# A change to a kernel

A Trainium2 kernel in raw Bass. Each change is traced through the code before it is run; then its result is given, and at the end why.

## The inputs

From the reference program:

~~~python
D_MODEL = 1024
BATCH = 1
SEQ = 256
DEPTH = 1
CHUNK = 64
N_META = 16
SB_BLOCK = 128
HEAD_DIM = 64
SB_HEADS = D_MODEL // 128
RW_HEADS = D_MODEL // 128
C_SB = SB_HEADS * HEAD_DIM
C_RW = RW_HEADS * HEAD_DIM
W_LORA = 64
A_LORA = 64
V_LORA = 32
G_LORA = 160
RW_COLS = 3 * C_RW + W_LORA + A_LORA + G_LORA
IN_COLS = 3 * C_SB + RW_COLS + 2 * D_MODEL
FFN_HIDDEN = ((8 * D_MODEL // 3 + 255) // 256) * 256
RMS_EPS = 1e-6
GN_EPS = 64e-5
GDN_HEADS = 4
GDN_DK = 128
GDN_DV = 128
HG_HEADS = 4
HG_DK = 128
HG_DV = 128
GDN_QK = GDN_HEADS * GDN_DK
GDN_V = GDN_HEADS * GDN_DV
HG_K = HG_HEADS * HG_DK
HG_V = HG_HEADS * HG_DV
D_MIX = GDN_V + HG_V
D_IN = 2 * GDN_QK + 2 * GDN_V + 2 * GDN_HEADS + 2 * HG_K + 2 * HG_V
CONV_K = 4
N_EXPERTS = 64
N_GROUPS = 8
TOPK_GROUPS = 4
TOP_K = 8
D_EXPERT = 256
D_SHARED = 256
ROUTE_SCALE = 2.5
MOE_BLOCK = 128
EPS = 1e-6
_drawn_inputs = setup_inputs
def setup_inputs(seed=0):
    out = dict(first_inputs(seed))
    for name, value in second_inputs(seed + 1).items():
        if name != "x":
            out[name + "_2"] = value
    return out
def setup_inputs(seed=0):
    import zlib
    import numpy as np
    out = dict(_drawn_inputs(seed))
    spreads = {}
    factors = {'ln_x_b': 2.996,
     'norm1_w_2': 4.291,
     'gdn_norm_w_2': 24.953,
     'hg_lb_2': 6.467,
     'hg_norm_w_2': 20.785,
     'final_norm_w_2': 8.74,
     'w_up': 2.712,
     'a0': 3.073,
     'norm2_w_2': 8.0,
     'router_bias_2': 6.68}
    for name, (base, spread) in spreads.items():
        noise = np.random.default_rng([zlib.crc32(name.encode()), seed]).standard_normal(out[name].shape)
        drawn = base * np.exp(spread * noise) if base else spread * noise
        out[name] = __import__('jax').numpy.asarray(drawn.astype(out[name].dtype))
    for name, factor in factors.items():
        out[name] = (out[name] * factor).astype(out[name].dtype)
    return out
~~~

## The kernel

This version passes the check below. Parts that the changes do not touch are left out, as marked.

~~~python
import numpy as np
import concourse.bass as bass
from concourse import mybir
from contextlib import ExitStack, nullcontext
F32 = mybir.dt.float32
F32R = mybir.dt.float32r
ALU = mybir.AluOpType
ACT = mybir.ActivationFunctionType
AX = mybir.AxisListType
P = 128
D = 1024
KD = D // P
N_META, SEQ = 16, 256
# ... lines 14 to 22 left out
FT = FFN // P
T2 = SEQ
GH = 4
NE, FE = 64, 256
SLOT = 4096
RING = 3
PIECE = 2048
RAW = 6
# ... lines 31 to 35 left out
class Signal:
    def __init__(self, nc, ctx, name, after=None):
        self.name = name
        self.sem = ctx.enter_context(nc.semaphore(name)) if after is None else after.sem
        self.first = self.value = 0 if after is None else after.value
    def count(self, n):
        return self.first + n
    def on(self, instruction, by=1):
        instruction.then_inc(self.sem, by)
        self.value += by
        return self.value
class Memory:
    def __init__(self, tensor, at, end):
        self.tensor, self.at, self.end = tensor, at, end
    def take(self, *shape):
        n = int(np.prod(shape))
        view = self.view(self.at, *shape)
        self.at += n
        assert self.at <= self.end, (self.at, self.end)
        return view
# ... lines 56 to 77 left out
def build(nc, a, out):
    ctx = ExitStack()
    with ctx:
        KEPT = -(-nc.sbuf_base // 32) * 32
        kept = ctx.enter_context(nc.sbuf_tensor("kept", [P, CONSTS + KD * T1], F32))
        total = SBUF_FLOATS - CONSTS - KD * T1 - RING * SLOT
        ring_stack = ExitStack()
        ring = ring_stack.enter_context(nc.sbuf_tensor("weight_ring", [P, RING, SLOT], F32))
# ... lines 86 to 89 left out
        def place_at(name, shape, at, dt=F32R):
            assert at % 8 == 0 and at + int(np.prod(shape[1:])) <= total
            return nc.alloc_sbuf_tensor_at(name, shape, dt, offset=BASE + 4 * at)
        bank = [ctx.enter_context(nc.psum_tensor(f"bank{i}", [P, 512], F32)) for i in range(8)]
        mem = Memory(kept, 0, CONSTS)
        view = Memory(first_kept, 0, FIRST).view
        ident = mem.take(P)
# ... lines 97 to 111 left out
        AT_ROW_SEL = mem.at
# ... lines 113 to 115 left out
        mod = mem.take(6 * KD)
# ... lines 117 to 133 left out
        V, S, G, T = nc.vector, nc.scalar, nc.gpsimd, nc.tensor
# ... lines 135 to 159 left out
        for n in range(0, FT, 4):
            rows = min(4, FT - n)
# ... lines 162 to 173 left out
        slot_freed = {}
        issued = [0]
        def slot(n):
            rows, width, _ = plan[n]
            return ring[:, n % RING, 0:rows * width].rearrange("p (k c) -> p k c", k=rows)
        def load_slots(sp, upto):
            while issued[0] < min(upto, len(plan)):
                n = issued[0]
                if n >= RING:
                    done, by = slot_freed[n - RING]
                    sp.wait_ge(done.sem, by)
# ... lines 185 to 196 left out
        def project(sources, n, tiles, evacuate, first_slot, n_slots, parts, owner=lambda m: ("act", "dve")[m % 2], banks=8,
                    between={}, late={}, block=None, weights_first=False, together=1, rows_from=0):
            x_hi, x_lo, w_hi, w_lo = parts
# ... lines 200 to 214 left out
            def operands(part):
                kind, i = part
                if kind == "x":
                    rows = slice(first_row[i], first_row[i] + sources[i].shape[1])
                    return sources[i], x_hi[:, rows, :], x_lo[:, rows, :]
                s, c0, w, _ = tiles[i]
                rows = plan[s][0]
                return slot(s)[:, :, c0:c0 + w], w_hi[i % CUT][:, 0:rows, 0:w], w_lo[i % CUT][:, 0:rows, 0:w]
            with nc.Block() if block is None else nullcontext(block) as block:
# ... lines 224 to 250 left out
                def _(dve):
                    def rest_of(part):
                        dve.wait_ge(s_thi.sem, split_at[part])
                        src, hi, lo = operands(part)
                        s_tlo.on(V.tensor_tensor(lo, src, hi.bitcast(F32), ALU.subtract))
# ... lines 256 to 274 left out
                def _(pe):
                    if together > 1:
                        source = tiles[0][3]
                        group = [operands(("w", m)) for m in range(together)]
                        pe.wait_ge(s_tlo.sem, split_at["w", together - 1])
                        for k in range(KD):
                            pe.wait_ge(late[source].sem, late[source].count(k + 1))
# ... lines 282 to 290 left out
                    for m, (s, c0, w, source) in enumerate(tiles):
                        if together > 1 and m < together:
                            continue
                        pe.wait_ge(s_tlo.sem, max(split_at["w", m], split_at.get(("x", source), 0)))
                        if m >= banks:
                            done, by = emptied[m - banks]
                            pe.wait_ge(done.sem, by)
                        _, hi, lo = operands(("w", m))
                        rows, r0 = plan[s][0], 0 if source in late else first_row[source]
                        for k in range(rows):
                            if source in late and together == 1 and m == first_late[source]:
                                pe.wait_ge(late[source].sem, late[source].count(k + 1))
# ... lines 303 to 401 left out
        with nc.Block() as block:
# ... lines 403 to 456 left out
            def _(pool):
# ... lines 458 to 478 left out
                at = 0
# ... lines 480 to 588 left out
        slot_freed[SB_OUT] = s_side, SIDE.index(("part", KD - 1)) + 1
# ... lines 590 to 883 left out
        R = mi.take(CT, CH)
# ... lines 885 to 986 left out
        updates = [sum(2 if keep_t[k] else 1 for k in range(i + 1)) for i in range(len(todo))]
# ... lines 988 to 1184 left out
        gate_of = lambda m: side_gates[:, m, :] if m < KD else late_gates[:, m - KD, :]
# ... lines 1186 to 1191 left out
        AT_X = -(-FIRST // 8) * 8
        AT_FMEM = AT_X + 4 * KD * T2
        AT_HID = AT_FMEM + 12 * T2
        x_hi, x_lo = place_at("merge_x_hi", [P, 2 * KD, T2], AT_X), place_at("merge_x_lo", [P, 2 * KD, T2], AT_X + 2 * KD * T2)
# ... lines 1196 to 1253 left out
        def merge(engine, m, psum):
# ... lines 1255 to 1258 left out
            engine.wait_ge(s_mix.sem, s_mix.on(V.tensor_tensor(merged[:, j, :], psum, gate_of(KD + j), ALU.mult)))
# ... lines 1260 to 1371 left out
        xT = hT[:, :, N_META:T1]
# ... lines 1373 to 1585 left out
        LATE_GATE = W_IN2 + 6
# ... lines 1587 to 1590 left out
        def late_gate_steps(pe, count):
            for _ in range(count):
                t, k = next(late_steps)
                if k == 0:
                    await_slot(pe, LATE_GATE + t // 4)
# ... lines 1596 to 1868 left out
                dve.wait_ge(dve_s.sem, marks["cut"])
# ... lines 1870 to 1901 left out
                pool.wait_ge(dve_s.sem, marks["cut"])
# ... lines 1903 to 2032 left out
        with nc.Block() as block:
# ... lines 2034 to 2102 left out
            def _(dve):
                dve.wait_ge(pe_s.sem, pe_s.value)
                vt = vtok.rearrange("p (h c) t -> p h c t", c=2)
                dve.wait_ge(dve_s.sem, dve_s.on(V.tensor_tensor(RR, vt[:, :, 1, :], pair(bank[3]), ALU.subtract)))
# ... lines 2107 to 2232 left out
        with nc.Block() as block:
# ... lines 2234 to 2238 left out
            def _(dve):
# ... lines 2240 to 2258 left out
                def mask(t):
                    r = 0 if t is None else t - NEAR + 1
                    dve.wait_ge(s_a.sem, 1 if t is None else t + 3)
# ... lines 2262 to 2285 left out
                for j in range(P // B32):
                    rows = slice(B32 * j, B32 * j + B32)
# ... lines 2288 to 2412 left out
        take = lambda name, shape, dt: ctx.enter_context(nc.sbuf_tensor(name, shape, dt))
        STEPS = 16
        raw_w = take("raw_weights", [P, RAW, PIECE], F32)
        w_hi, w_lo = take("weights_hi", [P, 4, PIECE], F32R), take("weights_lo", [P, 4, PIECE], F32R)
        x_hi, x_lo = take("x_hi", [P, KD, T2], F32R), take("x_lo", [P, KD, T2], F32R)
# ... lines 2418 to 2427 left out
        rows_dram = nc.dram_tensor("rows_scratch", [NE, 2 * T2], F32, kind="Internal").ap()
        tokens_dram = nc.dram_tensor("tokens_scratch", [T2, D], F32, kind="Internal").ap()
        stream_dram = nc.dram_tensor("stream_scratch", [T2, D], F32, kind="Internal").ap()
        gate_dram = nc.dram_tensor("gate_scratch", [D], F32, kind="Internal").ap()
        stream_row = take("stream_rows", [P, D], F32)
        again = Memory(kept, 2 * P, 2928)
# ... lines 2434 to 2436 left out
        ht_p = again.take(2, P)
        count_row = again.take(P)
        slot_id, slot_id64 = again.take(1), again.take(1)
        sums_m, sums_p = again.take(2, 2), again.take(2, 2)
        key_col, rank_col, gate_sum = again.take(1), again.take(1), again.take(2)
        gb = Memory(kept, AT_ROW_SEL, AT_ROW_SEL + T2).take(T2)
        token_id = Memory(kept, AT_RESET, AT_RESET + T2).take(T2)
        by_row = xg.rearrange("p j (r k) -> p j r k", k=KD)
        piece_at = lambda r: Memory(raw_w[:, r, :], 0, PIECE)
        pg_t = piece_at(3).take(2, T2)
        row_out = piece_at(3).view(2 * T2, 2 * T2)
        hB = piece_at(4).take(KD, T2)
        mm_ = piece_at(5)
        wr = mm_.take(KD, NE)
        scores, sel, rep, tmp64 = (mm_.take(2, NE) for _ in range(4))
        top8 = mm_.take(2, 8, 8)
        gsum, rank = mm_.take(2, 8), mm_.take(2, 8)
        cmp, eqm = mm_.take(2, 8, 8), mm_.take(2, 8, 8)
        total_w = mm_.take(2)
        keys, perm = mm_.take(NE), mm_.take(NE)
        place = mm_.take(2, NE)
        gate_rows = mm_.take(P)
        routed = (a["w_gate_2"][0], a["w_up_2"][0], a["w_down_2"][0])
        shared = (a["ws_gate_2"][0], a["ws_up_2"][0], a["ws_down_2"][0])
        def piece_view(ap, t):
            return ap.rearrange("p (k c) -> p k c", c=(FE, FE, D)[t])
        raw_ready = [Signal(nc, ctx, f"piece_ready{i}") for i in range(RAW)]
        s_lo = Signal(nc, ctx, "piece_lo_split")
        s_hi = Signal(nc, ctx, "piece_hi_split")
        s_pair_in = Signal(nc, ctx, "pair_gate_up_done")
        s_pair_down = Signal(nc, ctx, "pair_down_half_done")
        loads = [("split", 0, t, None) for t in range(3)] + [None]
        for i in range(STEPS):
            n = 4 + 6 * i
            loads += [("split", n, 0, i), ("split", n + 1, 1, i), ("split", n + 2, 0, 16 + i), ("split", n + 3, 1, 16 + i),
                      ("split", n + 4, 2, i), ("split", n + 5, 2, 16 + i)]
# ... lines 2473 to 2476 left out
        loads[0:3] = [("split", t, t, None) for t in range(3)]
        arrived, in_slot = [], [0] * RAW
# ... lines 2479 to 2483 left out
        def load_piece(sp, k):
            kind, _, t, rank_ = loads[k]
            if k >= RAW and loads[k - RAW] is not None:
                gone, n, _, _ = loads[k - RAW]
                if gone == "split":
                    sp.wait_ge(s_lo.sem, n + 1 if n < 3 else n)
                elif gone == "pair_in":
                    sp.wait_ge(s_pair_in.sem, n + 1)
                else:
                    sp.wait_ge(s_pair_down.sem, 2 * n + 2)
            if k >= EXPERT_LOADS:
                kind, into = loads[k][0], raw_w[:, k % RAW, :]
                if kind == "stream":
                    sp.wait_ge(s_str_out.sem, s_str_out.count(64))
                    into, rows = into.rearrange("p (c d) -> p c d", c=2), stream_dram.rearrange("(c p) d -> p c d", p=P)
                else:
                    into = into[:, 0:D]
                    rows = (gate_dram if kind == "gate_row" else a["final_norm_w_2"]).partition_broadcast(P)
                sp.dma_start(into, rows).then_inc(raw_ready[k % RAW].sem, 16)
                return
            if rank_ is None:
                source = shared[t]
            else:
# ... lines 2507 to 2513 stand in the diff
        s_sq3 = Signal(nc, ctx, "third_squares", after=s_x)
# ... lines 2515 to 2517 left out
        s_hb = Signal(nc, ctx, "router_x_scaled", after=s_t2)
# ... lines 2519 to 2529 stand in the diff
            pool_s.on(G.iota(slot_id, [[1, 1]], base=1, channel_multiplier=1, allow_small_or_imprecise_dtypes=True))
# ... lines 2531 to 2534 left out
            pool_s.on(G.memset(gb, 1.0))
# ... lines 2536 to 2540 left out
        def stream_squares(act, m):
            if m == 0:
# ... lines 2543 to 2548 stand in the diff
                s_rs3.on(S.activation(rs3, bank[0][:, 0:T2], ACT.Sqrt, bias=eps_rms, scale=1.0 / D))
        def stream_sum(pe, m):
            if m == KD - 1:
                pe.wait_ge(s_acc3.sem, s_acc3.count(KD - 2))
# ... lines 2553 to 2559 stand in the diff
        with nc.Block() as block:
# ... lines 2561 to 2567 left out
            def _(dve):
                dve.wait_ge(s_lnhi.sem, s_lnhi.count(1))
                s_olo.on(V.tensor_tensor(out2_lo[:, 0:GH, :], o_all[:, 0:GH, :], out2_hi[:, 0:GH, :].bitcast(F32), ALU.subtract), GH)
# ... lines 2571 to 2584 left out
        s_xhi = Signal(nc, ctx, "x_hi_ready")
        s_xlo = Signal(nc, ctx, "x_lo_ready")
        s_logits = Signal(nc, ctx, "router_logits")
        s_scores = Signal(nc, ctx, "router_scores")
# ... lines 2589 to 2592 left out
        s_ids = Signal(nc, ctx, "ids_ready")
        s_rank_in = Signal(nc, ctx, "rank_sources_copied")
        s_ranked = Signal(nc, ctx, "places_by_rank")
        s_rows_up = Signal(nc, ctx, "rank_rows_copied")
        s_rows_out = Signal(nc, ctx, "rank_rows_stored")
        s_xt = Signal(nc, ctx, "tokens_turned")
        s_xback = Signal(nc, ctx, "tokens_turned_back")
        s_xtc = Signal(nc, ctx, "tokens_copied")
        s_xt_out = Signal(nc, ctx, "tokens_stored")
        s_xg = Signal(nc, ctx, "rows_gathered")
        s_row_d = Signal(nc, ctx, "dense_gate_row")
        s_rows_m = Signal(nc, ctx, "single_rows")
        s_rows_p = Signal(nc, ctx, "pair_rows")
        s_gate = Signal(nc, ctx, "dense_gate_done")
        s_up = Signal(nc, ctx, "dense_up_done")
        s_down = Signal(nc, ctx, "dense_down_done")
        s_esig = Signal(nc, ctx, "dense_sigmoid")
        s_silu = Signal(nc, ctx, "dense_silu")
        s_gated = Signal(nc, ctx, "dense_silu_times_gate")
        s_ehid = Signal(nc, ctx, "dense_hidden")
# ... lines 2613 to 2636 left out
        s_str_t = Signal(nc, ctx, "stream_turned", after=s_x2lo)
        s_str_c = Signal(nc, ctx, "stream_copied", after=s_strsq)
        s_str_out = Signal(nc, ctx, "stream_stored", after=s_stracc)
# ... lines 2640 to 2643 left out
        gate_row = piece_at((EXPERT_LOADS + 1) % RAW).take(D)
        norm_row = piece_at((EXPERT_LOADS + 2) % RAW).take(D)
# ... lines 2646 to 2651 stand in the diff
            dve0 = dve_s.value
            @block.sync
# ... lines 2654 to 2664 stand in the diff
                pool.wait_ge(pool_s.sem, pool_s.on(G.memset(lt8, 1.0)))
                pool_s.on(G.affine_select(out=lt8, in_=lt8, compare_op=ALU.is_gt, fill=0.0, base=0,
# ... lines 2667 to 2683 stand in the diff
                    else:
                        pool.wait_ge(s_got.sem, 4 * i)
                    for j in range(2):
                        pool.indirect_dma_start(xg[:, j, :], None, tokens_dram[:, :],
# ... lines 2688 to 2717 stand in the diff
                            cut = slice(half * 512, half * 512 + 512)
                            for f in range(2):
                                for h, w in ((hid_hi, hi), (hid_lo, hi), (hid_hi, lo)):
                                    first = e == 0 and f == 0 and w is hi and h is hid_hi
# ... lines 2722 to 2724 left out
                def gather(i, q):
                    if q == 0:
                        pe.wait_ge(s_xg.sem, 32 * (i + 1))
                    if i == 0 and q == 0:
                        pe.wait_ge(s_silu.sem, 2)
# ... lines 2730 to 2732 left out
                    elif q == 1 and i >= 1:
                        pe.wait_ge(s_pair_t.sem, i)
                    for d in (2 * q, 2 * q + 1):
                        for j in range(2):
                            at = (d % 2) * T2 + j * P
                            t = T.transpose(bank[GOT_BANK[q]][:, at:at + P], by_row[:, j, :, d], ident)
                    t.then_inc(s_got.sem, 1)
                def single_in(i):
                    n = 4 + 6 * i + 2
                    pe.wait_ge(s_lo.sem, n + 1)
# ... lines 2743 to 2759 left out
                def single_down(i):
                    n = 4 + 6 * i + 5
                    pe.wait_ge(s_lo.sem, n)
# ... lines 2763 to 2771 left out
                def pair_in(i):
                    k = PAIR_AT + 12 * i
                    for j in range(4):
                        pe.wait_ge(raw_ready[(k + j) % RAW].sem, arrived[k + j])
# ... lines 2776 to 2787 left out
                def pair_down(i):
                    k = PAIR_AT + 12 * i + 4
                    for j in range(2):
                        pe.wait_ge(raw_ready[(k + j) % RAW].sem, arrived[k + j])
                    pe.wait_ge(s_pair_t.sem, i + 1)
                    for half in range(2):
                        cut = slice(half * 512, half * 512 + 512)
                        for f in range(2):
                            for j, lanes in enumerate(HALF):
                                mm = T.matmul(bank[5 + half][lanes, :], ht_p[:, f, lanes],
                                              piece_view(raw_w[:, (k + j) % RAW, :], 2)[:, f, cut], start=(f == 0), stop=(f == 1))
                        mm.then_inc(s_pair_down.sem, 1)
                def scatter(i, put, ready, done):
                    pe.wait_ge(s_put.sem, 8 * i + 2)
                    for half in range(2):
# ... lines 2803 to 2807 left out
                        if half == 0 and i == STEPS - 1 and put is put_p:
                            s_left.on(mm)
                    mm.then_inc(done.sem, 1)
                pe.wait_ge(small_in.sem, small_in.value)
                for k in range(KD):
                    pe.wait_ge(s_hbs.sem, s_hbs.count(k + 1))
                    for c in range(2):
# ... lines 2815 to 2842 stand in the diff
                    T.matmul(bank[7][0:NE, NE:NE + 1], rep[:, c, :], ones[:, 0:1], start=(c == 0), stop=(c == 1))
                T.matmul(bank[6][:, 2 * P:2 * P + NE], upper_strict, rep[:, 0, :], start=True, stop=True)
# ... lines 2845 to 2850 stand in the diff
                    T.transpose(bank[6][0:NE, c * P:c * P + P], place[:, c, :], ident)
# ... lines 2852 to 2862 stand in the diff
                    product(i + 1, 1)
                    if i == 0:
# ... lines 2865 to 2883 left out
            def _(act):
                def split(n):
                    k = split_at[n]
                    act.wait_ge(raw_ready[k % RAW].sem, arrived[k])
                    i, j = (n - 4) // 6, (n - 4) % 6
                    if n >= 4 and n != 7:
                        if j == 0 and i == 0:
                            act.wait_ge(s_gate.sem, 1)
                        elif j == 1 and i == 0:
                            act.wait_ge(s_up.sem, 1)
                        elif j == 2 and i == 0:
                            act.wait_ge(s_down.sem, 1)
                        elif j < 2:
                            act.wait_ge(s_one_in.sem, i)
                        elif j == 2:
                            act.wait_ge(s_down.sem, i + 1)
                        elif j == 3:
                            act.wait_ge(s_one_down.sem, 2 * i)
                        else:
                            act.wait_ge((s_gate, s_up)[j - 4].sem, i + 2)
                    S.activation(w_hi[:, n % 4, :], raw_w[:, k % RAW, :], ACT.Copy).then_inc(s_hi.sem, 1)
                def sigmoid(e):
                    act.wait_ge(s_gate.sem, e + 1)
                    if e >= 1:
                        act.wait_ge(s_hlo.sem, e)
                    S.activation(esig, bank[4][:, :], ACT.Sigmoid).then_inc(s_esig.sem, 1)
                def hidden_hi(e):
                    act.wait_ge(s_ehid.sem, e + 1)
# ... lines 2912 to 2914 left out
                def got(i, q):
                    act.wait_ge(s_got.sem, 4 * i + q + 1)
                    b = pair_dims(bank[GOT_BANK[q]])
                    S.activation(xm_hi[:, 2 * q:2 * q + 2, :], b[:, :, 0:P], ACT.Copy).then_inc(s_got_hi.sem, 1)
                    S.activation(xp[:, 2 * q:2 * q + 2, :], b[:, :, P:2 * P], ACT.Copy).then_inc(s_got_p.sem, 1)
                def out_hi(half):
                    S.activation(y_hi[:, half * 512:half * 512 + 512], bank[5 + half][:, :], ACT.Copy).then_inc(s_yhi.sem, 1)
# ... lines 2922 to 2959 stand in the diff
                for i in range(STEPS):
                    more = i + 1 < STEPS
                    n = 4 + 6 * i
                    sigmoid(i + 1)
                    split(n + 4)
# ... lines 2965 to 2968 left out
                    split(n + 5)
# ... lines 2970 to 3005 left out
            def _(dve):
                def rest_of(n):
                    done = n + 1 if n < 3 else n
                    dve.wait_ge(s_hi.sem, done)
                    k = split_at[n]
                    V.tensor_tensor(w_lo[:, n % 4, :], raw_w[:, k % RAW, :], w_hi[:, n % 4, :].bitcast(F32),
                                    ALU.subtract).then_inc(s_lo.sem, 1)
                def silu(e):
                    dve.wait_ge(s_esig.sem, e + 1)
                    V.tensor_tensor(esig, bank[4][:, :], esig, ALU.mult).then_inc(s_silu.sem, 1)
                    dve.wait_ge(s_silu.sem, e + 1)
                    if e >= 1:
                        dve.wait_ge(s_row_d.sem, 16 * e)
                    both = esig.rearrange("p (f t) -> p f t", f=2)
                    V.tensor_tensor(both, both, gb.unsqueeze(1).broadcast_to([P, 2, T2]), ALU.mult).then_inc(s_gated.sem, 1)
                def hidden(e):
                    dve.wait_ge(s_gated.sem, e + 1)
                    dve.wait_ge(s_up.sem, e + 1)
                    V.tensor_tensor(esig, esig, bank[5][:, :], ALU.mult).then_inc(s_ehid.sem, 1)
                def hidden_lo(e):
                    dve.wait_ge(s_hhi.sem, e + 1)
                    V.tensor_tensor(hid_lo[:, :, :].rearrange("p f t -> p (f t)"), esig,
                                    hid_hi[:, :, :].rearrange("p f t -> p (f t)").bitcast(F32), ALU.subtract).then_inc(s_hlo.sem, 1)
                def got_lo(i, q):
                    dve.wait_ge(s_got_hi.sem, 4 * i + q + 1)
                    dve.wait_ge(s_got_p.sem, 4 * i + q + 1)
                    V.tensor_tensor(xm_lo[:, 2 * q:2 * q + 2, :], pair_dims(bank[GOT_BANK[q]])[:, :, 0:P],
                                    xm_hi[:, 2 * q:2 * q + 2, :].bitcast(F32), ALU.subtract).then_inc(s_got_lo.sem, 1)
                def out_lo(half, ready):
                    cut = slice(half * 512, half * 512 + 512)
                    dve.wait_ge(s_yhi.sem, ready + half)
                    V.tensor_tensor(y_lo[:, cut], bank[5 + half][:, :], y_hi[:, cut].bitcast(F32), ALU.subtract).then_inc(s_ylo.sem, 1)
                def spreads(i):
                    if i == 0:
                        dve.wait_ge(s_str_out.sem, s_str_out.count(64))
                    if i >= 2:
                        dve.wait_ge(s_one_put.sem, i - 1)
                        dve.wait_ge(s_pair_put.sem, i - 1)
                    dve.wait_ge(s_rows_m.sem, 16 * (i + 1))
                    V.tensor_scalar(put_m[:, i % 2, :], rows_m[:, 0, :], slot_id, None, ALU.is_equal).then_inc(s_put.sem, 1)
                    dve.wait_ge(s_rows_p.sem, 32 * (i + 1))
                    V.tensor_scalar(put_p[:, i % 2, :], rows_p[:, 0, :], slot_id64, None, ALU.is_equal).then_inc(s_put.sem, 1)
                    dve.wait_ge(s_put.sem, 8 * i + 2)
                    V.tensor_tensor(chosen_m[:, 0, :], rows_m[:, 1, :], put_m[:, i % 2, :].bitcast(F32), ALU.mult)
                    V.tensor_tensor(chosen_p[:, 0, :], rows_p[:, 1, :], put_p[:, i % 2, :].bitcast(F32), ALU.mult)
                    V.tensor_tensor(chosen_m[:, 1, :], token_id, put_m[:, i % 2, :].bitcast(F32), ALU.mult).then_inc(s_put.sem, 1)
                    V.tensor_tensor(chosen_p[:, 1, :], token_id, put_p[:, i % 2, :].bitcast(F32), ALU.mult).then_inc(s_put.sem, 1)
                    dve.wait_ge(s_put.sem, 8 * i + 4)
                    V.tensor_reduce(sums_m[:, i % 2, :], chosen_m[:, :, :], AX.X, ALU.add).then_inc(s_put.sem, 1)
                    V.tensor_reduce(sums_p[:, i % 2, :], chosen_p[:, :, :], AX.X, ALU.add).then_inc(s_put.sem, 1)
                    dve.wait_ge(s_put.sem, 8 * i + 6)
                    V.tensor_copy(slot_token[:, 0:1], sums_m[:, i % 2, 1:2]).then_inc(s_put.sem, 1)
                    V.tensor_copy(slot_token[:, 1:2], sums_p[:, i % 2, 1:2]).then_inc(s_put.sem, 1)
# ... lines 3059 to 3072 stand in the diff
                    for g in range(8):
                        last = V.max(top8[:, c, g, :], sel[:, c, 8 * g:8 * g + 8])
# ... lines 3075 to 3090 left out
                for c in range(2):
# ... lines 3092 to 3094 left out
                    step(V.tensor_scalar(g8(tmp64), grp, 1.0, -NEG, ALU.subtract, ALU.mult))
# ... lines 3096 to 3100 left out
                step(V.tensor_tensor(scores, scores, rep, ALU.mult))
                step(V.tensor_reduce(total_w, scores, AX.X, ALU.add))
# ... lines 3103 to 3110 stand in the diff
                dve_s.on(V.scalar_tensor_tensor(out=keys[expert, :], in0=bank[7][expert, 0:NE], scalar=64.0, in1=count_row[expert, 0:NE],
                                                op0=ALU.mult, op1=ALU.subtract))
                step(V.scalar_tensor_tensor(out=key_col[expert, :], in0=bank[7][expert, NE:NE + 1], scalar=64.0, in1=slot_id[expert, :],
                                            op0=ALU.mult, op1=ALU.subtract))
                step(V.tensor_scalar(keys[expert, :], keys[expert, :], key_col[expert, :], None, ALU.is_gt))
                step(V.tensor_reduce(rank_col[expert, :], keys[expert, :], AX.X, ALU.add))
                V.tensor_scalar(perm[expert, :], count_row[expert, 0:NE], 1.0, rank_col[expert, :], ALU.subtract,
# ... lines 3118 to 3137 stand in the diff
                    more = i + 1 < STEPS
                    n = 4 + 6 * i
                    silu(i + 1)
                    rest_of(n + 4)
# ... lines 3142 to 3146 left out
                    rest_of(n + 5)
# ... lines 3148 to 3156 left out
                    V.tensor_tensor(ht_lo[:, :, :].rearrange("p f t -> p (f t)"), bank[7][:, 0:FE],
                                    ht_hi[:, :, :].rearrange("p f t -> p (f t)").bitcast(F32), ALU.subtract).then_inc(s_one_tlo.sem, 1)
# ... lines 3159 to 3184 left out
                for k in range(EXPERT_LOADS, len(loads)):
                    dve.wait_ge(raw_ready[k % RAW].sem, arrived[k])
# ... lines 3187 to 3242 left out
~~~

## The check

Each version is built for the chip and then run in the instruction-level simulator with its race detector on. The run must end, and the outputs must be finite and agree with the reference within bounds. A version can fail by a data race, a semaphore race, a deadlock, NaN or inf, wrong values, a read of memory that it has not written, or a refusal by the build. The simulator fills memory that was never written with NaN and refuses most reads of bytes that still belong to an earlier tile. The race detector takes semaphore waits and drains, with what follows from them, as order. Queue order serves between TensorE's matmuls and transposes, except in the row-tile case below; on another engine it does not order a compute instruction's write after an earlier compute instruction's read, whatever the distance. It also counts as data races, when nothing orders them, two engines on one PSUM bank and 32-partition quadrant, reads included; two matmuls from different row tiles of one tiling mode into one bank and quadrant; and two Pool instructions in which different Q7 cores both read or both write the same 16 partitions, the cores being counted from each operand's start partition. A wait on an engine's compute instruction covers its earlier compute instructions. Most reads of SBUF or PSUM bytes last written under another tensor's name are refused, padding included.

## Change 1, to the kernel above

~~~diff
--- before.py
+++ after.py
@@ -2507,7 +2507,8 @@
                 source = routed[t][nc.sync.value_load(ids[0:1, rank_:rank_ + 1], min_val=0, max_val=NE - 1)]
                 if len(source.shape) == 3:
                     source = source.rearrange("a r c -> (a r) c")
-            rows = source.rearrange("(k p) c -> p k c", p=P) if t == 2 else source.rearrange("(p k) c -> p k c", k=KD)
+            plain = t == 2 or rank_ is None
+            rows = source.rearrange("(k p) c -> p k c", p=P) if plain else source.rearrange("(p k) c -> p k c", k=KD)
             sp.dma_start(piece_view(raw_w[:, k % RAW, :], t), rows).then_inc(raw_ready[k % RAW].sem, 16)
         squares3 = place_at("third_squares", [P, KD, T2], AT_MIX2, F32)
         rs3 = esig[:, 0:T2]
@@ -2519,11 +2520,14 @@
         s_hbs = Signal(nc, ctx, "router_x_shifted", after=s_acc2)
         mixed0 = dve_s.value
         def router_loads(sp):
+            done, by = slot_freed[LATE_GATE + 1]
+            sp.wait_ge(done.sem, by)
+            load_piece(sp, 0)
+            load_piece(sp, 1)
             done, by = slot_freed[W_OUT2 + 1]
             sp.wait_ge(done.sem, by)
             small_in.on(sp.dma_start(wr, a["w_router_2"][0].rearrange("(k p) e -> p k e", p=P)), 16)
-            for k in range(3):
-                load_piece(sp, k)
+            load_piece(sp, 2)
         def router_tables(pool):
             pool_s.on(G.iota(count_row, [[1, P]], base=1, channel_multiplier=0, allow_small_or_imprecise_dtypes=True))
             pool_s.on(G.iota(token_id, [[1, T2]], base=0, channel_multiplier=0, allow_small_or_imprecise_dtypes=True))
@@ -2543,6 +2547,8 @@
                 s_rs3.on(S.activation(rs3[:, 0:1], one_col, ACT.Sqrt))
             act.wait_ge(dve_s.sem, mixed0 + m + 1)
             s_sq3.on(S.activation(squares3[:, m, :], xT[:, m, :], ACT.Square))
+            if m in (4, 5):
+                shared_hi(act, m - 4)
             if m == KD - 1:
                 act.wait_ge(s_sum3.sem, s_sum3.count(1))
                 act.wait_ge(s_rs3.sem, s_rs3.count(1))
@@ -2553,7 +2559,15 @@
                 T.matmul(bank[0][:, 0:T2], ones, squares3[:, 0, :], start=True, stop=False)
                 pe.wait_ge(s_sq3.sem, s_sq3.count(KD))
                 s_sum3.on(T.matmul(bank[0][:, 0:T2], ones, squares3[:, KD - 1, :], start=False, stop=True))
+        def shared_hi(act, n):
+            act.wait_ge(raw_ready[n].sem, arrived[n])
+            S.activation(w_hi[:, n, :], raw_w[:, n, :], ACT.Copy).then_inc(s_hi.sem, 1)
+        def shared_lo(dve, n):
+            dve.wait_ge(s_hi.sem, n + 1)
+            V.tensor_tensor(w_lo[:, n, :], raw_w[:, n, :], w_hi[:, n, :].bitcast(F32), ALU.subtract).then_inc(s_lo.sem, 1)
         def stream_inverse(dve, m):
+            if m in (5, 6):
+                shared_lo(dve, m - 5)
             if m == KD - 1:
                 dve.wait_ge(s_rs3.sem, s_rs3.count(2))
                 s_rs3.on(V.reciprocal(rs3, rs3))
@@ -2646,6 +2660,7 @@
         last_sq = piece_at((EXPERT_LOADS + 3) % RAW).take(2, D)
         chosen_row = (chosen_m, chosen_p)
         GOT_BANK = (4, 7, 4, 7)
+        BACK_BANK = (6, 7, 4, 5)
         pair_dims = lambda b: b[:, :].rearrange("p (a b) -> p a b", b=T2)
         tail_at = {}
         with nc.Block() as block:
@@ -2654,11 +2669,12 @@
             def _(sp):
                 sp.wait_ge(s_ids.sem, 1)
                 sp.wait_ge(s_xt.sem, 4)
+                sp.wait_ge(s_xlo.sem, KD)
                 for k in range(4, len(loads)):
                     if k == 5:
-                        sp.wait_ge(s_str_out.sem, s_str_out.count(64))
+                        sp.wait_ge(s_rows_up.sem, 1)
+                    if k == 9:
                         sp.wait_ge(s_rows_out.sem, 16)
-                        sp.wait_ge(s_rows_up.sem, 1)
                     load_piece(sp, k)
             @block.gpsimd
             def _(pool):
@@ -2667,17 +2683,22 @@
                                           pattern=[[1, 8], [-1, 8]], channel_multiplier=0))
                 pool.wait_ge(s_rows_up.sem, 1)
                 pool.dma_start(rows_dram, row_out[0:NE, :]).then_inc(s_rows_out.sem, 16)
+                def gate_of(e):
+                    pool.wait_ge(s_gated.sem, e)
+                    pool.dma_start(gb, rows_dram[e - 1, T2:2 * T2].partition_broadcast(P)).then_inc(s_row_d.sem, 16)
                 pool.wait_ge(s_rows_out.sem, 16)
                 for i in range(STEPS):
-                    pool.wait_ge(s_gated.sem, i + 1)
-                    pool.dma_start(gb, rows_dram[i, T2:2 * T2].partition_broadcast(P)).then_inc(s_row_d.sem, 16)
                     if i >= 1:
+                        gate_of(i + 1)
                         pool.wait_ge(s_put.sem, 8 * i)
                     m = 16 + i
                     pool.dma_start(rows_m.rearrange("p a t -> p (a t)"), rows_dram[m].partition_broadcast(P)).then_inc(s_rows_m.sem, 16)
                     for j, half in enumerate(HALF):
                         pool.dma_start(rows_p[half].rearrange("p a t -> p (a t)"),
                                        rows_dram[32 + 2 * i + j].partition_broadcast(64)).then_inc(s_rows_p.sem, 16)
+                    if i == 0:
+                        gate_of(1)
+                        pool.wait_ge(s_xback.sem, 4)
                     pool.wait_ge(s_put.sem, 8 * i + 8)
                     if i == 0:
                         pool.wait_ge(s_xt_out.sem, 32)
@@ -2688,30 +2709,32 @@
                                                 bass.IndirectOffsetOnAxis(ap=slot_token[:, j:j + 1], axis=0)).then_inc(s_xg.sem, 16)
             @block.tensor
             def _(pe):
-                def product(e, t):
+                def product(e, t, half=None):
                     n = t if e == 0 else 4 + 6 * (e - 1) + t
                     pe.wait_ge(s_lo.sem, n + 1 if e == 0 else n)
-                    if e == 0:
-                        pe.wait_ge(s_xlo.sem, 4)
-                        pe.wait_ge(s_str_c.sem, s_str_c.count(5))
-                    elif e == 1 and t == 0:
-                        pe.wait_ge(s_silu.sem, 1)
-                    elif t == 0:
+                    if e == 1 and t == 0:
+                        pe.wait_ge(s_xlo.sem, KD + 4)
+                    elif e > 1 and t == 0:
                         pe.wait_ge(s_got_lo.sem, 4 * e - 1)
                         pe.wait_ge(s_got_p.sem, 4 * e - 1)
                     hi, lo = piece_view(w_hi[:, n % 4, :], t), piece_view(w_lo[:, n % 4, :], t)
-                    for f in range(2):
+                    for f in range(2) if half is None else (half,):
                         out_ = bank[4 + t][:, f * T2:f * T2 + T2]
                         cut = slice(f * P, f * P + P)
                         for d in range(KD):
+                            if e == 0 and t == 0 and f == 0:
+                                pe.wait_ge(s_xlo.sem, d + 1)
                             T.matmul(out_, hi[:, d, cut], x_hi[:, d, :], start=(d == 0), stop=False)
                             T.matmul(out_, hi[:, d, cut], x_lo[:, d, :], start=False, stop=False)
                             mm = T.matmul(out_, lo[:, d, cut], x_hi[:, d, :], start=False, stop=(d == KD - 1))
-                    mm.then_inc((s_gate, s_up)[t].sem, 1)
+                    if half != 0:
+                        mm.then_inc((s_gate, s_up)[t].sem, 1)
                 def down(e):
                     n = 2 if e == 0 else 4 + 6 * (e - 1) + 4
                     pe.wait_ge(s_lo.sem, n + 1 if e == 0 else n)
                     pe.wait_ge(s_hlo.sem, e + 1)
+                    if e == 0:
+                        pe.wait_ge(s_str_c.sem, s_str_c.count(5))
                     hi, lo = piece_view(w_hi[:, n % 4, :], 2), piece_view(w_lo[:, n % 4, :], 2)
                     for c in range(2):
                         for half in range(2):
@@ -2815,28 +2838,17 @@
                         mm = T.matmul(bank[6 + c][:, 0:NE], hB[:, k, c * P:c * P + P], wr[:, k, :],
                                       start=(k == 0), stop=(k == KD - 1))
                 mm.then_inc(s_logits.sem, 1)
+                product(0, 0)
                 for c in range(2):
                     for half in range(2):
                         for j in range(4):
                             t = T.transpose(bank[2 * c + half][:, j * P:j * P + P], hB[:, 4 * half + j, c * P:c * P + P], ident)
                         t.then_inc(s_xt.sem, 1)
-                pe.wait_ge(s_xtc.sem, 4)
-                for q in range(4):
-                    for k in (2 * q, 2 * q + 1):
-                        for c in range(2):
-                            at = (k % 2) * T2 + c * P
-                            t = T.transpose(bank[q][:, at:at + P], by_row[:, c, :, k], ident)
-                    t.then_inc(s_xback.sem, 1)
-                t = T.transpose(bank[7][0:KD, 3 * P:4 * P], mod[:, 5 * KD:6 * KD], ident)
-                s_str_t.on(t)
-                for c in range(2):
-                    if c == 1:
-                        pe.wait_ge(s_str_c.sem, s_str_c.count(3))
-                    for half in range(2):
-                        for j in range(4):
-                            t = T.transpose(bank[4 + half][:, j * P:j * P + P], xT[:, 4 * half + j, c * P:c * P + P], ident)
-                        s_str_t.on(t)
+                pe.wait_ge(s_scores.sem, 2)
+                s_str_t.on(T.transpose(bank[7][0:KD, 3 * P:4 * P], mod[:, 5 * KD:6 * KD], ident))
+                product(0, 1, 0)
                 pe.wait_ge(s_chosen.sem, 1)
+                pe.wait_ge(s_str_c.sem, s_str_c.count(1))
                 for c in range(2):
                     T.matmul(bank[7][:, 0:NE], ones, rep[:, c, :], start=(c == 0), stop=(c == 1))
                 for c in range(2):
@@ -2845,6 +2857,13 @@
                 T.matmul(bank[6][:, 2 * P + NE:3 * P], ones, rep[:, 0, :], start=True, stop=False)
                 mm = T.matmul(bank[6][:, 2 * P + NE:3 * P], upper_strict, rep[:, 1, :], start=False, stop=True)
                 mm.then_inc(s_count.sem, 1)
+                def stream_turn(c):
+                    pe.wait_ge(s_xtc.sem, 2 * c + 2)
+                    for half in range(2):
+                        for j in range(4):
+                            t = T.transpose(bank[2 * c + half][:, j * P:j * P + P], xT[:, 4 * half + j, c * P:c * P + P], ident)
+                        s_str_t.on(t)
+                stream_turn(0)
                 pe.wait_ge(s_perm.sem, 2)
                 T.matmul(bank[7][0:1, 2 * P:2 * P + NE], slot_id[0:NE, :], perm[0:NE, :], start=True, stop=True)
                 for c in range(2):
@@ -2852,11 +2871,19 @@
                 for c in range(2):
                     t = T.transpose(bank[6][0:NE, T2 + c * P:T2 + c * P + P], scores[:, c, :], ident)
                 t.then_inc(s_turned.sem, 1)
+                stream_turn(1)
                 pe.wait_ge(s_rank_in.sem, 1)
                 mm = T.matmul(bank[6][0:NE, :], perm[0:NE, :], pg_t[0:NE, :, :].rearrange("p a t -> p (a t)"), start=True, stop=True)
                 mm.then_inc(s_ranked.sem, 1)
-                product(0, 0)
-                product(0, 1)
+                product(0, 1, 1)
+                for q, b in enumerate(BACK_BANK):
+                    done, by = ((s_rows_up, 1), (s_ids, 1), (s_silu, 1), (s_ehid, 1))[q]
+                    pe.wait_ge(done.sem, by)
+                    for k in (2 * q, 2 * q + 1):
+                        for c in range(2):
+                            at = (k % 2) * T2 + c * P
+                            t = T.transpose(bank[b][:, at:at + P], by_row[:, c, :, k], ident)
+                    t.then_inc(s_xback.sem, 1)
                 down(0)
                 for i in range(STEPS):
                     product(i + 1, 0)
@@ -2922,38 +2949,40 @@
                 for j in range(KD):
                     act.wait_ge(s_hb.sem, s_hb.count(j + 1))
                     s_hbs.on(S.activation(hB[:, j, :], hB[:, j, :], ACT.Identity, bias=mod[:, 3 * KD + j:3 * KD + j + 1]))
-                split(0)
-                split(1)
+                for j in range(KD):
+                    act.wait_ge(s_hbs.sem, s_hbs.count(j + 1))
+                    S.activation(x_hi[:, j, :], hB[:, j, :], ACT.Copy).then_inc(s_xhi.sem, 1)
                 act.wait_ge(s_logits.sem, 1)
                 for c in range(2):
                     S.activation(scores[:, c, :], bank[6 + c][:, 0:NE], ACT.Sigmoid).then_inc(s_scores.sem, 1)
+                sigmoid(0)
                 for b in range(4):
                     act.wait_ge(s_xt.sem, b + 1)
                     S.activation(xg[:, b // 2, (b % 2) * 512:(b % 2) * 512 + 512], bank[b][:, :], ACT.Copy).then_inc(s_xtc.sem, 1)
                 for c in range(2):
                     act.wait_ge(s_xtc.sem, 4)
                     act.dma_start(tokens_dram[c * P:c * P + P, :], xg[:, c, :]).then_inc(s_xt_out.sem, 16)
-                for q in range(4):
-                    act.wait_ge(s_xback.sem, q + 1)
-                    S.activation(x_hi[:, 2 * q:2 * q + 2, :], pair_dims(bank[q]), ACT.Copy).then_inc(s_xhi.sem, 1)
                 act.wait_ge(s_str_t.sem, s_str_t.count(1))
                 s_str_c.on(S.activation(gate_rows[0:KD, :], bank[7][0:KD, 3 * P:4 * P], ACT.Copy))
+                split(2)
                 for half in range(2):
                     act.wait_ge(s_str_t.sem, s_str_t.count(half + 2))
-                    s_str_c.on(S.activation(stream_row[:, half * 512:half * 512 + 512], bank[4 + half][:, :], ACT.Copy))
+                    s_str_c.on(S.activation(stream_row[:, half * 512:half * 512 + 512], bank[half][:, :], ACT.Copy))
                 for half in range(2):
                     act.wait_ge(s_str_t.sem, s_str_t.count(half + 4))
-                    s_str_c.on(S.activation(chosen_row[half].rearrange("p a t -> p (a t)"), bank[4 + half][:, :], ACT.Copy))
+                    s_str_c.on(S.activation(chosen_row[half].rearrange("p a t -> p (a t)"), bank[2 + half][:, :], ACT.Copy))
                 act.wait_ge(s_str_c.sem, s_str_c.count(5))
                 s_str_out.on(act.dma_start(gate_dram.rearrange("(k p) -> k p", p=P), gate_rows[0:KD, :]), 16)
                 s_str_out.on(act.dma_start(stream_dram[0:P, :], stream_row[:, :]), 16)
                 for half in range(2):
                     s_str_out.on(act.dma_start(stream_dram[P:T2, half * 512:half * 512 + 512],
                                                chosen_row[half].rearrange("p a t -> p (a t)")), 16)
-                split(2)
-                sigmoid(0)
+                split(4)
                 hidden_hi(0)
-                split(4)
+                act.wait_ge(s_up.sem, 1)
+                for q, b in enumerate(BACK_BANK):
+                    act.wait_ge(s_xback.sem, q + 1)
+                    S.activation(x_hi[:, 2 * q:2 * q + 2, :], pair_dims(bank[b]), ACT.Copy).then_inc(s_xhi.sem, 1)
                 split(5)
                 split(6)
                 split(7)
@@ -3059,14 +3088,15 @@
                 def step(instruction):
                     dve.wait_ge(dve_s.sem, dve_s.on(instruction))
                 def token_lo(q):
-                    dve.wait_ge(s_xhi.sem, q + 1)
-                    V.tensor_tensor(x_lo[:, 2 * q:2 * q + 2, :], pair_dims(bank[q]), x_hi[:, 2 * q:2 * q + 2, :].bitcast(F32),
+                    dve.wait_ge(s_xhi.sem, KD + q + 1)
+                    V.tensor_tensor(x_lo[:, 2 * q:2 * q + 2, :], pair_dims(bank[BACK_BANK[q]]), x_hi[:, 2 * q:2 * q + 2, :].bitcast(F32),
                                     ALU.subtract).then_inc(s_xlo.sem, 1)
                 for j in range(KD):
                     s_hb.on(V.scalar_tensor_tensor(out=hB[:, j, :], in0=xT[:, j, :], scalar=gain2[:, j:j + 1], in1=rs3,
                                                    op0=ALU.mult, op1=ALU.mult))
-                rest_of(0)
-                rest_of(1)
+                for j in range(KD):
+                    dve.wait_ge(s_xhi.sem, j + 1)
+                    V.tensor_tensor(x_lo[:, j, :], hB[:, j, :], x_hi[:, j, :].bitcast(F32), ALU.subtract).then_inc(s_xlo.sem, 1)
                 dve.wait_ge(s_scores.sem, 2)
                 step(V.tensor_tensor(sel, scores, bc(small[:, 128:192], 2), ALU.add))
                 for c in range(2):
@@ -3103,8 +3133,7 @@
                 step(V.reciprocal(total_w, total_w))
                 for c in range(2):
                     dve_s.on(V.tensor_scalar(scores[:, c, :], scores[:, c, :], total_w[:, c:c + 1], 2.5, ALU.mult, ALU.mult))
-                token_lo(0)
-                token_lo(1)
+                silu(0)
                 dve.wait_ge(dve_s.sem, dve_s.value)
                 dve.wait_ge(s_count.sem, 1)
                 expert = slice(0, NE)
@@ -3118,20 +3147,19 @@
                                 ALU.is_equal).then_inc(s_perm.sem, 1)
                 V.scalar_tensor_tensor(out=place, in0=bank[6][:, 2 * P:3 * P].rearrange("p (a b) -> p a b", b=NE), scalar=1.0, in1=rep,
                                        op0=ALU.add, op1=ALU.mult).then_inc(s_perm.sem, 1)
-                token_lo(2)
-                token_lo(3)
+                rest_of(2)
                 dve.wait_ge(s_turned.sem, 1)
                 V.tensor_scalar(ids[0:1, :], bank[7][0:1, 2 * P:2 * P + NE], 1.0, None, ALU.subtract).then_inc(s_ids.sem, 1)
                 V.tensor_copy(pg_t[expert, :, :].rearrange("p a t -> p (a t)"), bank[6][expert, :]).then_inc(s_rank_in.sem, 1)
                 dve.wait_ge(s_ranked.sem, 1)
                 V.tensor_copy(row_out[expert, :], bank[6][expert, :]).then_inc(s_rows_up.sem, 1)
-                rest_of(2)
-                silu(0)
                 hidden(0)
                 hidden_lo(0)
                 rest_of(4)
+                spreads(0)
+                for q in range(4):
+                    token_lo(q)
                 rest_of(5)
-                spreads(0)
                 rest_of(6)
                 rest_of(7)
                 for i in range(STEPS):
~~~

### Trace

1. The diff, hunk by hunk.
 - `load_piece`: with `rank_ is None`, the shared gate and up weights use the `(k p)` row layout.
 - `router_loads`: pieces 0 and 1 load after `slot_freed[LATE_GATE + 1]`; `wr` and piece 2 load after `W_OUT2 + 1`.
 - `stream_squares` and `stream_inverse`: `shared_hi` and `shared_lo` split pieces 0 and 1 earlier (`s_hi`, `s_lo`).
 - `BACK_BANK = (6, 7, 4, 5)` is new.
 - Sync: adds `s_xlo >= KD`. At k=5 the `s_str_out` and `s_rows_out` waits go and `s_rows_up` stays; `s_rows_out` moves to k=9.
 - Pool: `gate_of(e)` is reordered and `s_xback >= 4` added.
 - PE: `product` gains a half argument and runs earlier; `down(0)` waits for `s_str_c` 5; the stream transposes move to banks 0 to 3; the back-turn moves after the dense products.
 - ACT: x_hi comes from hB in 8 steps, then from the back-turn in 4; the stream copies read banks 0 to 3.
 - DVE: x_lo has 8+4 steps, silu(0) is earlier, and spreads(0) precedes `token_lo`.

2. Weight layout. `product(0, t)` contracts `hi[:, d, cut]` with `x_hi[:, d, :]`. x_hi now comes from `hB[:, d, :]`, and `wr` for the same hB is loaded as `(k p) e -> p k e`, so feature = d*128+p. Shared gate and up need `(k p)`, which `plain` gives. Experts keep `(p k)`, matching `by_row[..., k]`. Consistent.

3. Counts of `s_hi` and `s_lo`. `shared_hi` n=0,1 brings `s_hi` to 1, 2; `split(2)` gives 3; `split(4)` gives 4. `rest_of(2)` waits for 3 and `rest_of(4)` for 4. `product(0,0)` waits for `s_lo` 1, `product(0,1)` for 2, `down(0)` for 3. These match.

4. Counts of `s_xhi` and `s_xlo`. ACT gives 1..8 from hB, then 9..12. `token_lo(q)` waits for `KD + q + 1` = 9..12, and `product(1,0)` waits for `s_xlo` 12. The x_hi overwrite follows `act.wait_ge(s_up.sem, 1)`, which comes after all of product(0,*). The x_lo overwrite follows s_xhi 9, hence the same point. Closed.

5. Is there a cycle? PE runs product(0,0), which needs s_xlo 8. DVE reaches that through ACT's copies of hB, which need only s_hbs. ACT's `sigmoid(0)` needs s_gate 1, which is given. DVE's `silu(0)` needs s_esig 1. `product(0,1,1)` raises s_up 1, then the back-turn waits for s_rows_up, s_ids, s_silu and s_ehid. `hidden(0)` needs s_gated 1 and s_up 1. ACT's `split(4)` needs piece 4, which sync loads after s_ids 1, s_xt 4 and s_xlo 8. `spreads(0)` needs rows_m and rows_p, and pool starts those DMAs before `gate_of(1)`. Pool's s_xback 4 does not hang on spreads(0). No cycle is visible.

6. Banks. `stream_turn(0)` writes banks 0 and 1 after `s_xtc` 2, and `stream_turn(1)` writes banks 2 and 3 after 4, so ACT has read them. The mod transpose in bank 7 waits for `s_scores` 2. ACT's read of bank 7 is followed by the PE wait `s_str_c.count(1)` before `bank[7][:, 0:NE]` is written. Back-turn bank 6 waits for s_rows_up (its last reader), bank 7 for s_ids, bank 4 for s_silu, bank 5 for s_ehid. Closed.

7. Slot 4. hB is `piece_at(4)`; load k=4 overwrites it. Its readers are the logits matmuls and transposes (s_xt 4), and the ACT and DVE reads (s_xlo 8, each DVE step following its s_xhi). The new wait closes this.

8. Slot 3. `pg_t` and `row_out` are in `piece_at(3)`, first overwritten by k=9 (9 % 6 = 3). `if k == 9: sp.wait_ge(s_rows_out.sem, 16)` covers the store of row_out, and k=5..8 use slots 5, 0, 1, 2. Closed.

9. Slot 5. `mm_ = piece_at(5)`. Takes: wr 512, the four score arrays to 1024, top8 1152, gsum and rank 1184, cmp and eqm 1440, total_w 1442, keys and perm 1570, place 1698, `gate_rows = mm_.take(P)` 1698..1825. Load k=5 writes `raw_w[:, 5 % 6, :]`, all 2048 columns on all partitions, covering gate_rows on partitions 0 to 7. Who still reads slot 5 when it is issued?

10. The compute readers (scores, perm, place, keys) finish before s_ranked and hence `s_rows_up` 1. The other reader is a DMA: `s_str_out.on(act.dma_start(gate_dram..., gate_rows[0:KD, :]), 16)`. ACT issues it after `act.wait_ge(s_str_c.sem, s_str_c.count(5))`. Is it complete, or even issued, at s_rows_up 1?

11. Following s_rows_up backwards: DVE's copy waits for s_ranked; that PE matmul waits for s_rank_in and follows `stream_turn(1)`, which waits for s_xtc 4. PE has also seen `s_str_c.count(1)`, so the ACT write of gate_rows is ordered. Nothing in that chain waits for s_str_c 5 or any s_str_out. ACT still has `split(2)` and four 512-column copies, the last two needing stream_turn(1), before it issues the DMA. DVE's `rest_of(2)` ties the chain only to split(2).

12. Might another sync wait hold k=5? Sync waits for s_ids 1, s_xt 4, s_xlo 8 and s_rows_up 1. In `load_piece`, k=5 < RAW skips the reuse wait, and `k >= EXPERT_LOADS` concerns the tail. Piece 4's load brings in no stream store. DVE's `s_str_out` wait in spreads(0) is later and does not reach sync at k=5. The removed `sp.wait_ge(s_str_out.sem, s_str_out.count(64))` was the direct one. The Trainium skill's DMA page states that only the full completion semaphore shows a DMA finished and that nothing orders DMAs across the engines, so the ACT and sync queues give these two DMAs no order either.

13. Other places: chosen_m and chosen_p are overwritten in spreads(0) after `s_str_out.count(64)`, closed. The early loads into raw_w 0 and 1, and the early w_hi and w_lo 0 and 1, depend on address overlaps in lines left out; no verdict is drawn there.

14. Weighing: the one open access is the SBUF write by load k=5 against the DMA read of gate_rows in slot 5, unordered on every schedule. If the load wins, gate_dram gets weight data too, but a race detector would report the pair first. The forecast is a data race on raw_w slot 5, columns 1698 to 1825, partitions 0 to 7.

Verdict before the run: it fails with a data race (chance of passing: 5 in 100).

### Result

The version failed with a data race.

~~~text
RaceCondition: Single-core race (core 0)
WRITE(raw_weights) without proper synchronization with prior op READ(raw_weights) that updates pair_level_blocks to 46, but this WRITE only waited on pair_level_blocks >= 30. Both are SDMA packets (numbered per (queue, engine) ring, over the whole run, in the order their producers registered them): prior is packets on HWDGE queue of Activation (qActDynamicHW) engines 0,1,2,3,4,5,6,7 (#7 on engine 0); current is packets on HWDGE queue of SP (qSPDynamicHW) engines 0,1,2,3,4,5,6,7,8,9,10,11,12,13,14,15 (#182 on engine 0): different DMA queues, and nothing but a waited semaphore orders packets acr [cut]
Prior Instruction I-17915 : ACT DMACopy wait:S[head_out_copied]>=28 out=[dt.float32@gate_scratch_set:[[128, 8], [1, 128]]] in=[dt.float32@raw_weights_set+11938:[[12288, 8], [1, 128]]] queue=qActDynamicHW mode=Copy oob_is_err=True cce_op=AluOpType.bypass single_packet=False ant_dge_precooked=True  update:S[pair_level_blocks]+=16
Current Instruction I-10512 :  SP DMACopy out=[dt.float32@raw_weights_set+10240:[[12288, 128], [1, 2048]], R64[SP_bcreg0_lo:SP_bcreg0_hi]] in=[dt.float32@in_w_up_2_set:R[SP_tmp_10510][[2048, 128], [1, 2048]], R64[SP_bcreg0_lo:SP_bcreg0_hi]] queue=qSPDynamicHW mode=Copy oob_is_err=True cce_op=AluOpType.bypass single_packet=False ant_dge_precooked=True  update:S[piece_ready5]+=16
~~~

## Trying a fix

Steps 9 to 12 found it. Offset 11938 minus slot 5's 10240 is column 1698, `gate_rows`; I-17915 is its store, raising `pair_level_blocks` (`s_str_out`) from 30 to 46. I-10512 is load k=5. The sync engine needs the full `count(64)`, since four stores share the semaphore.

~~~diff
--- before.py
+++ after.py
@@ -2673,4 +2673,5 @@
                 for k in range(4, len(loads)):
                     if k == 5:
+                        sp.wait_ge(s_str_out.sem, s_str_out.count(64))
                         sp.wait_ge(s_rows_up.sem, 1)
                     if k == 9:
~~~

Load k=5 now follows all four stores, the one from `gate_rows` included. No cycle arises: those stores need `stream_turn(1)` and the ACT copies, and `split(2)` needs only piece 2, loaded earlier; none needs piece 5. The `s_rows_out` wait may stay at k=9, because only slot 3 holds `row_out`. A hidden later fault, likely over addresses in left-out lines, is the remaining risk. Chance of passing: 86 in 100.

The patched version passed the check.

The run confirms that load k=5 has to follow the `gate_rows` store; the patched version was not run on a chip. The patch cures the fault by putting back one removed wait. It gives up that part of the change: k=5 and the loads behind it also wait for the three stream stores, which read nothing in slot 5. No other printed place needs mending: `spreads(0)` already waits for `count(64)`.

## Why change 1 failed

A DMA may refill a buffer only when its write is ordered after the read of every DMA that reads the buffer. Within one ring, a later packet's write comes after an earlier packet's read; across rings, as here, the rings give no order, and a wait that covers the reader's full completion count does. The rule comes from the message ("different DMA queues, and nothing but a waited semaphore orders packets acr", where the print is cut) and from the Trainium skill's DMA page. Before the change, the full `s_str_out` count at `k == 5` protected slot 5. A chip is exposed too: weight data could reach `gate_dram`. How often is not run.

The trace in hindsight. Steps 9 to 12 decided it, and they hold. Step 9's sum recounts to 1698 (512, 1024, 1152, 1184, 1440, 1442, 1570, 1698). Step 11's claim holds on the printed lines: `s_str_c` 5 needs ACT's four stream copies, and no printed PE or DVE line on the way to `s_rows_up` waits for all of them. Step 13 left open the early loads of pieces 0 and 1, which rest on left-out lines. The patched version keeps those loads and passes, which settles the doubt for the simulator only.

To carry over. When a wait before a buffer's refill is dropped and a compute signal is left to guard it, list every DMA that still reads any sub-view of that buffer, and check that something orders the refill after its reads, as a wait for its full completion count does, on the refilling engine or in that signal's chain, or as the same rings do where the refill's packets follow its reads.
